# A change to a kernel

A Trainium2 kernel in Tile. Each change is traced through the code before it is run; then its result is given, and at the end why.

## The inputs

From the reference program:

~~~python
D_MODEL = 1024
BATCH = 1
SEQ = 1024
DEPTH = 1
SSM_WIDTH = D_MODEL // 2
SSM_GROUP = 16
SSM_GROUPS = SSM_WIDTH // SSM_GROUP
SSM_STATE = 64
SSM_CHUNK_MAX = 512
DT_MIN = 1e-3
DT_MAX = 1e-1
ATTN_HEADS = 8
HEAD_DIM = 64
ATTN_WIDTH = ATTN_HEADS * HEAD_DIM
IDX_HEADS = 8
IDX_DIM = 64
IDX_SCALE = (IDX_HEADS * IDX_DIM) ** -0.5
TOPK_MAX = 256
Q_BLOCK = 128
RMS_EPS = 1e-6
IN_WIDTHS = (
    SSM_WIDTH,
    SSM_WIDTH,
    ATTN_WIDTH,
    HEAD_DIM,
    HEAD_DIM,
    ATTN_WIDTH,
    IDX_HEADS * IDX_DIM,
    IDX_DIM,
    IDX_HEADS,
    D_MODEL,
    D_MODEL,
)
IN_COLS = sum(IN_WIDTHS)
IN_SPLITS = tuple(int(s) for s in np.cumsum(IN_WIDTHS)[:-1])
kernel_name = "hybrid_s5_dsa_gated_parallel"
_drawn_inputs = setup_inputs
def setup_inputs(seed: int = 0) -> dict:
    key = jax.random.key(seed)
    ks = jax.random.split(key, 20)
    f32 = jnp.float32
    G, N, P = SSM_GROUPS, SSM_STATE, SSM_GROUP
    def nrm(k, shape, std):
        return jax.random.normal(k, shape, f32) * std
    n_idx = jnp.arange(N, dtype=f32)
    return {
        "x": nrm(ks[0], (BATCH, SEQ, D_MODEL), 1.0),
        "c": nrm(ks[1], (BATCH, D_MODEL), 1.0),
        "norm_g": 1.0 + nrm(ks[2], (DEPTH, D_MODEL), 0.02),
        "w_mod": nrm(ks[3], (DEPTH, D_MODEL, 3 * D_MODEL), 0.5 * D_MODEL ** -0.5),
        "b_mod": nrm(ks[4], (DEPTH, 3 * D_MODEL), 0.01),
        "w_in": nrm(ks[5], (DEPTH, D_MODEL, IN_COLS), D_MODEL ** -0.5),
        "a_re": -0.5 + nrm(ks[6], (DEPTH, G, N), 0.01),
        "a_im": math.pi * n_idx + nrm(ks[7], (DEPTH, G, N), 0.01),
        "b_re": nrm(ks[8], (DEPTH, G, N, P), (2 * P) ** -0.5),
        "b_im": nrm(ks[9], (DEPTH, G, N, P), (2 * P) ** -0.5),
        "c_re": nrm(ks[10], (DEPTH, G, P, N), N ** -0.5),
        "c_im": nrm(ks[11], (DEPTH, G, P, N), N ** -0.5),
        "d_skip": nrm(ks[12], (DEPTH, SSM_WIDTH), 1.0),
        "log_dt": jax.random.uniform(ks[13], (DEPTH, G), f32,
                                     minval=math.log(DT_MIN), maxval=math.log(DT_MAX)),
        "w_glu": nrm(ks[14], (DEPTH, SSM_WIDTH, 2 * SSM_WIDTH), SSM_WIDTH ** -0.5),
        "b_glu": nrm(ks[15], (DEPTH, 2 * SSM_WIDTH), 0.01),
        "w_a_o": nrm(ks[16], (DEPTH, SSM_WIDTH, D_MODEL), SSM_WIDTH ** -0.5),
        "w_b_o": nrm(ks[17], (DEPTH, ATTN_WIDTH, D_MODEL), ATTN_WIDTH ** -0.5),
        "w_out": nrm(ks[18], (DEPTH, D_MODEL, D_MODEL), D_MODEL ** -0.5),
        "final_g": 1.0 + nrm(ks[19], (D_MODEL,), 0.02),
    }
def setup_inputs(seed=0):
    import zlib
    import numpy as np
    out = dict(_drawn_inputs(seed))
    spreads = {}
    factors = {'norm_g': 8.0,
     'b_mod': 8.0,
     'a_re': 64.0,
     'a_im': 64.0,
     'b_re': 64.0,
     'b_im': 64.0,
     'c_re': 64.0,
     'c_im': 64.0,
     'log_dt': 64.0,
     'b_glu': 58.521,
     'final_g': 7.936}
    for name, (base, spread) in spreads.items():
        noise = np.random.default_rng([zlib.crc32(name.encode()), seed]).standard_normal(out[name].shape)
        drawn = base * np.exp(spread * noise) if base else spread * noise
        out[name] = __import__('jax').numpy.asarray(drawn.astype(out[name].dtype))
    for name, factor in factors.items():
        out[name] = (out[name] * factor).astype(out[name].dtype)
    return out
~~~

## The kernel

This version passes the check below. Parts that the changes do not touch are left out, as marked.

~~~python
import math
from contextlib import ExitStack
import concourse.bass as bass
import concourse.tile as tile
from concourse import mybir
from concourse.masks import make_identity
from concourse._compat import with_exitstack
F32 = mybir.dt.float32
F32R = mybir.dt.float32r
BF = mybir.dt.bfloat16
I32 = mybir.dt.int32
AF = mybir.ActivationFunctionType
OP = mybir.AluOpType
AX = mybir.AxisListType
PSUM = bass.MemoryType.PSUM
DRAM = bass.MemoryType.DRAM
D = 1024
L = 1024
NT = L // 128
ND = D // 128
IDX_SCALE = 512.0 ** -0.5
TOPK = 256
EPS = 1e-6
NEG = -3.0e38
XA, ZA, Q, K, V, ZB, QI, KI, WI, GA, GB = (
    0, 512, 1024, 1536, 1600, 1664, 2176, 2688, 2752, 2760, 3784)
@with_exitstack
def tile_hybrid(ctx, tc, x, c, norm_g, w_mod, b_mod, w_in, a_re, a_im, b_re, b_im,
                c_re, c_im, d_skip, log_dt, w_glu, b_glu, w_a_o, w_b_o, w_out,
                final_g, out):
    nc = tc.nc
    x, norm_g, w_mod, b_mod, w_in = x[0], norm_g[0], w_mod[0], b_mod[0], w_in[0]
    a_re, a_im, b_re, b_im, c_re, c_im = (t[0] for t in (a_re, a_im, b_re, b_im, c_re, c_im))
    d_skip, log_dt, w_glu, b_glu = d_skip[0], log_dt[0], w_glu[0], b_glu[0]
    w_a_o, w_b_o, w_out, out = w_a_o[0], w_b_o[0], w_out[0], out[0]
    def f32(ap):
        return ap.bitcast(F32)
    const = ctx.enter_context(tc.tile_pool(name="const", bufs=1))
    wpool = ctx.enter_context(tc.tile_pool(name="wpool", bufs=2))
    stage = ctx.enter_context(tc.tile_pool(name="stage", bufs=3))
    hpool = ctx.enter_context(tc.tile_pool(name="hpool", bufs=1))
    psd = ctx.enter_context(tc.tile_pool(name="psd", bufs=2, space=PSUM))
    ps_a = ctx.enter_context(ExitStack())
    ps1 = ps_a.enter_context(tc.tile_pool(name="ps1", bufs=5, space=PSUM))
    spill = ctx.enter_context(tc.tile_pool(name="spill", bufs=1, space=DRAM))
    def bank(name):
        return ps1.tile([128, 512], F32, name=name, tag="b1")
    dense = [0, 3]
    def dense_bank(name):
        dense[0] += 1
        if dense[0] % dense[1] == 2:
            return ps1.tile([128, 512], F32, name=name, tag="d3", bufs=1)
        return psd.tile([128, 512], F32, name=name, tag="d")
    ident = const.tile([128, 128], F32, name="ident")
    make_identity(nc, ident)
    ones = const.tile([128, 1], F32, name="ones")
    nc.gpsimd.memset(ones, 1.0)
    def staged(name, dtype=F32, shape=(128, L)):
        return stage.tile(list(shape), dtype, name=name, tag="sg")
    def split(src, hi, lo, hi_eng=None, lo_eng=None):
        (hi_eng or nc.scalar.copy)(hi, src)
        (lo_eng or nc.vector).tensor_sub(lo, src, f32(hi))
    def order(later, earlier):
        tc.add_manual_dep(later.ins, earlier.ins.name, mybir.DependencyInfo(
            mybir.DependencyClass.NoSync, mybir.DependencyReason.DATA), reason="order")
    def rstd_of(t, n=1):
        a, b, y, r = (t[:, i * n:(i + 1) * n] for i in range(4))
        nc.vector.tensor_scalar(a, a, 1.0 / D, EPS, op0=OP.mult, op1=OP.add)
        nc.scalar.sqrt(b, a)
        nc.vector.reciprocal(y, b)
        if n == 1:
            nc.vector.scalar_tensor_tensor(b, y, a, y, op0=OP.mult, op1=OP.mult)
        else:
            nc.vector.tensor_mul(b, y, y)
            nc.vector.tensor_mul(b, b, a)
        nc.vector.tensor_scalar(b, b, -0.5, 1.5, op0=OP.mult, op1=OP.add)
        nc.vector.tensor_mul(r, y, b)
        return r
    first = []
    def behind(inst):
        if first:
            order(inst, first[-1])
    def load_w(src, c0, ncols, nkt, name, early=True, rows=None):
        with tc.high_priority() if early else ExitStack():
            raw = wpool.tile([128, nkt, ncols], F32, name=name + "_w", tag="wraw")
            cols_ = src[:, c0:c0 + ncols]
            if rows:
                for kt in range(nkt):
# ... lines 89 to 92 left out
            hi = wpool.tile([128, nkt, ncols], F32R, name=name + "_wh", tag="whi")
            lo = wpool.tile([128, nkt, ncols], F32R, name=name + "_wl", tag="wlo")
# ... lines 95 to 98 left out
    def pace(lead, number):
        Pace.lead, Pace.number, Pace.done = lead, number, 0
    def paced(inst):
        if Pace.done < Pace.number:
            after = Pace.lead[Pace.done * len(Pace.lead) // Pace.number]
            order(inst, after)
            Pace.done += 1
    def three(ps, wh, wl, rh, rl, first, last):
        paced(nc.tensor.matmul(ps, wh, rh, start=first, stop=False))
        paced(nc.tensor.matmul(ps, wh, rl, start=False, stop=False))
        mm = nc.tensor.matmul(ps, wl, rh, start=False, stop=last)
        paced(mm)
        return mm
    def parts(n, name):
        return ([hpool.tile([128, L], F32R, name=f"{name}_{e}{k}", tag=f"h_{e}{k}") for k in range(n)]
                for e in ("hi", "lo"))
    def project(src, c0, m, rh, rl, nkt, name, early=True, pieces=(0, 1), rows=None):
        wh, wl = load_w(src, c0, m, nkt, name, early, rows)
        for j in pieces:
            sl = slice(512 * j, 512 * j + 512)
            ps = dense_bank(f"{name}_ps")
            for kt in range(nkt):
                three(ps[:m], wh[:, kt], wl[:, kt], rh[kt][:, sl], rl[kt][:, sl],
                      kt == 0, kt == nkt - 1)
            yield ps[:m], sl
    T = 8
    yds = []
    qd = spill.tile([8, 128, L], F32, name="qd")
    kd = spill.tile([2, 128, L], F32, name="kd")
    vd = spill.tile([64, L], F32, name="vd")
    zad = spill.tile([4, 128, L], F32, name="zad")
    zbd = spill.tile([4, 128, L], F32, name="zbd")
    gad = spill.tile([ND, 128, L], F32, name="gad")
    gated = spill.tile([1, D], F32, name="gated")
    gbd = spill.tile([ND, 128, L], F32, name="gbd")
    s5 = ctx.enter_context(ExitStack())
    p2 = s5.enter_context(tc.tile_pool(name="p2a", bufs=1))
    with ExitStack() as st:
        p0 = st.enter_context(tc.tile_pool(name="p0", bufs=2))
        rows = p0.tile([32, 128], F32, name="rows", bufs=1)
        x_sb, wm, wq = [], [], []
        def load_x(t):
            x_sb.append(p0.tile([128, D], F32, name=f"x_sb{t}", tag="x_sb", bufs=8))
            nc.sync.dma_start(x_sb[t], x[128 * t:128 * t + 128])
        def load_mod(dt):
            wq.append(p0.tile([128, 384], F32, name=f"wq{dt}", tag="wq", bufs=3))
            nc.sync.dma_start(wq[dt], w_in[128 * dt:128 * dt + 128, QI:QI + 384])
            wm.append(p0.tile([128, ND, 2, 128], F32, name=f"wm{dt}", tag="wm", bufs=3))
            for s in range(2):
                dma = nc.sync.dma_start(wm[dt][:, :, s], w_mod[:, 1024 * s + 128 * dt:1024 * s + 128 * dt + 128].rearrange(
                    "(kt p) m -> p kt m", p=128))
            return dma
# ... lines 151 to 164 left out
        cols = const.tile([128, 32], F32, name="cols")
        nc.vector.tensor_copy(cols, ps[:, :32])
        sc = const.tile([128, 8], F32, name="sc")
        tanh = nc.scalar.activation(sc, cols[:, 0:8], AF.Tanh, scale=0.5)
        nc.vector.scalar_tensor_tensor(sc, sc, 1.0, cols[:, 0:8], op0=OP.add, op1=OP.mult)
        nc.vector.tensor_scalar_mul(sc, sc, 0.5)
        root = const.tile([128, 1], F32, name="root")
        order(nc.scalar.sqrt(root, ones), tanh)
        xT = [staged(f"xT{k}") if k < 2 else hpool.tile([128, L], F32, name=f"xT{k}", tag=f"h_lo{k}")
              for k in range(ND)]
        def turn(half):
            for t2 in range(4 * half, 4 * half + 4, 2):
                stat = p0.tile([128, 8], F32, name=f"st{t2}", tag="st", bufs=4)
                for t in (t2, t2 + 1):
                    junk = p0.tile([128, D], BF, name=f"junk{t}", tag="junk", bufs=1)
                    nc.scalar.activation(junk, x_sb[t], AF.Square, accum_out=stat[:, t - t2:t - t2 + 1])
                rstd = rstd_of(stat, 2)
                for t in (t2, t2 + 1):
# ... lines 183 to 194 left out
        def summed(dt):
            acc = p0.tile([128, 2, 128], F32, name=f"acc{dt}", tag="acc", bufs=2)
            ac2 = p0.tile([128, 2, 2, 128], F32, name=f"ac2{dt}", tag="ac2", bufs=2)
            ac3 = p0.tile([128, 2, 128], F32, name=f"ac3{dt}", tag="ac3", bufs=2)
# ... lines 199 to 202 left out
            for kt in (5, 6):
                nc.gpsimd.tensor_mul(ac2[:, kt - 5], wm[dt][:, kt],
                                     sc[:, kt:kt + 1, None].to_broadcast([128, 2, 128]))
            nc.scalar.activation(ac3, wm[dt][:, 7], AF.Copy, scale=sc[:, 7:8])
            nc.gpsimd.tensor_add(ac2[:, 0], ac2[:, 0], ac2[:, 1])
            nc.gpsimd.tensor_add(ac2[:, 0], ac2[:, 0], ac3)
# ... lines 209 to 211 left out
        def modulation(dt):
            wqh[dt], wql[dt] = (p0.tile([128, 384], F32R, name=f"wq{e}{dt}", tag=f"wq{e}", bufs=3) for e in "hl")
            split(wq[dt], wqh[dt], wql[dt], lo_eng=nc.gpsimd)
            summed(dt)
            ab[dt] = t = p0.tile([128, 2], F32, name=f"ab{dt}", tag="ab", bufs=3)
            nc.vector.tensor_add(t, mp[:, 2 * dt:2 * dt + 2], cols[:, 16 + dt:32:8])
            nc.vector.scalar_tensor_tensor(t[:, 1:2], t[:, 1:2], 1.0, cols[:, 8 + dt:9 + dt],
                                           op0=OP.add, op1=OP.mult)
# ... lines 220 to 224 left out
        for dt in range(ND):
            if dt and dt + 1 < ND:
                modulation(dt + 1)
            hf = p0.tile([128, L], F32, name=f"hf{dt}", tag="hf", bufs=2)
            scale, bias = ab[dt][:, 1:2], ab[dt][:, 0:1]
            for sl in [slice(512 * j, 512 * j + 512) for j in range(2)] if dt < 2 else [slice(0, L)]:
                nc.scalar.activation(h_hi[dt][:, sl], xT[dt][:, sl], AF.Identity, scale=scale, bias=bias)
                nc.scalar.activation(hf[:, sl], xT[dt][:, sl], AF.Identity, scale=scale, bias=bias)
                last_lo = nc.vector.tensor_sub(h_lo[dt][:, sl], hf[:, sl], f32(h_hi[dt][:, sl]))
                for m in range(3):
# ... lines 235 to 240 left out
    bipool = att.enter_context(tc.tile_pool(name="bipool", bufs=1, side="right"))
    search = ctx.enter_context(ExitStack())
    scpool = search.enter_context(tc.tile_pool(name="scpool", bufs=1, side="right"))
    def halved(pss):
        return [(ps, slice(512 * j, 512 * j + 512)) for j, ps in enumerate(pss)]
    def hi_lo(parts, name, n=128):
        hi, lo = staged(name + "_th", F32R), staged(name + "_tl", F32R)
        for ps, sl in parts:
            split(ps[:n], hi[:n, sl], lo[:n, sl])
        return f32(hi), f32(lo)
    def stack_q(parts, dst_a, dst_b, name):
        hi, lo = hi_lo(parts, name)
        nc.scalar.dma_start(f32(dst_a[0:64]), hi[0:64])
        nc.scalar.dma_start(f32(dst_a[64:128]), lo[0:64])
        nc.scalar.dma_start(f32(dst_b[0:64]), lo[64:128])
        nc.scalar.dma_start(f32(dst_b[64:128]), hi[64:128])
    def stack_k(parts, dst_h, dst_l, name):
        hi, lo = hi_lo(parts, name, 64)
        for o in (0, 64):
            nc.scalar.dma_start(f32(dst_h[o:o + 64]), hi[0:64])
            nc.scalar.dma_start(f32(dst_l[o:o + 64]), lo[0:64])
    def chunks(w):
        n = w if w <= 512 else w // 2
        return [(o, n) for o in range(0, w, n)]
    groups = ((7, 5, 3), (6, 4, 2))
    score, bias = {}, {}
    for i in range(NT):
        w = 128 * (i + 1)
        bias[i] = bipool.tile([128, w], BF, name=f"bias{i}")
        if i >= 2:
            score[i] = scpool.tile([128, w], F32, name=f"score{i}")
    least, most = (scpool.tile([128, 6], F32, name=n) for n in ("least", "most"))
    leads = []
    with ExitStack() as st:
        p1 = st.enter_context(tc.tile_pool(name="p1", bufs=1, reuse_waits="tile"))
        qs = p1.tile([128, 8, L], F32R, name="qi_s")
        ks = p1.tile([128, 2, L], F32R, name="ki_s")
        for m in range(3):
            stack_q(halved(qps[m]), qs[:, 2 * m], qs[:, 2 * m + 1], f"qi{m}")
        def small(name):
            return p2.tile([128, 48], F32, name=name)
        par = {}
        for nm, src in (("ar", a_re), ("ai", a_im)):
            rw = p1.tile([48, 128], F32, name=nm + "_rows", bufs=1)
# ... lines 285 to 297 left out
        sg, nsg = (p2.tile([128, 1], F32, name=n) for n in ("sg", "nsg"))
# ... lines 299 to 301 left out
        MAGIC = 12582912.0
        th, mag, n_ = small("th"), small("mag"), small("n_")
        e0, e1, ei = small("e0"), small("e1"), p2.tile([128, 48], I32, name="ei")
        def exp_(v):
            start = nc.vector.tensor_scalar(e0, v, 88.0, -87.0, op0=OP.min, op1=OP.max)
            nc.vector.tensor_scalar(n_, e0, 1.0 / math.log(2.0), MAGIC, op0=OP.mult, op1=OP.add)
            nc.vector.tensor_scalar(n_, n_, MAGIC, None, op0=OP.subtract)
            for cw in (0.693359375, -2.12194440e-4):
                nc.vector.scalar_tensor_tensor(e0, n_, -cw, e0, op0=OP.mult, op1=OP.add)
            nc.vector.tensor_scalar(ei, n_, 127.0, 8388608.0, op0=OP.add, op1=OP.mult)
            nc.vector.tensor_scalar_mul(e1, e0, 1.0 / 5040)
            for k in range(6, 0, -1):
                nc.vector.scalar_tensor_tensor(e1, e1, 1.0 / math.factorial(k), e0,
                                               op0=OP.add, op1=OP.mult)
            nc.vector.tensor_scalar(v, v, -87.0, None, op0=OP.is_ge)
            nc.vector.tensor_mul(v, v, f32(ei))
            nc.vector.scalar_tensor_tensor(v, e1, 1.0, v, op0=OP.add, op1=OP.mult)
# ... lines 319 to 323 left out
        nc.vector.tensor_scalar(n_, th, 1.0 / (2 * math.pi), MAGIC, op0=OP.mult, op1=OP.add)
        nc.vector.tensor_scalar(n_, n_, MAGIC, None, op0=OP.subtract)
        for cw in (6.28125, 0.0019350051879882812, 3.019916050e-07):
            nc.vector.scalar_tensor_tensor(th, n_, -cw, th, op0=OP.mult, op1=OP.add)
        nc.vector.tensor_scalar(th, th, 3.1415925, -3.1415925, op0=OP.min, op1=OP.max)
        sn, cs = small("sn"), small("cs")
        nc.scalar.activation(sn, th, AF.Sin)
        nc.scalar.activation(cs, th, AF.Sin, scale=0.5)
        nc.vector.tensor_mul(cs, cs, cs)
        nc.vector.tensor_scalar(cs, cs, -2.0, 1.0, op0=OP.mult, op1=OP.add)
# ... lines 334 to 346 left out
        nc.vector.scalar_tensor_tensor(t1, abr, -1.0, ai, op0=OP.add, op1=OP.mult)
        nc.vector.tensor_sub(cid, cid, t1)
        nc.vector.tensor_mul(cid, cid, den)
        nc.vector.tensor_scalar_mul(cid, cid, sg)
        pr, pi = (p2.tile([128, 32, 9], F32, name=n) for n in ("pr", "pi"))
        nc.vector.memset(pr[:, :, 0], 1.0)
        nc.vector.memset(pi[:, :, 0], 0.0)
        nc.vector.tensor_copy(pr[:, :, 1], abr[:, 0:32])
        nc.vector.tensor_copy(pi[:, :, 1], abi[:, 0:32])
        for k in (1, 2, 4):
            s_, d_ = slice(1, k + 1), slice(k + 1, 2 * k + 1)
            ur, ui = (p1.tile([128, 32, k], F32, name=f"{n}{k}", tag=n, bufs=1) for n in ("ur", "ui"))
            kr = pr[:, :, k:k + 1].to_broadcast([128, 32, k])
            ki = pi[:, :, k:k + 1].to_broadcast([128, 32, k])
            nc.vector.tensor_mul(ur, pi[:, :, s_], ki)
            nc.vector.tensor_mul(ui, pi[:, :, s_], kr)
            nc.vector.tensor_mul(pr[:, :, d_], pr[:, :, s_], kr)
            nc.vector.tensor_mul(pi[:, :, d_], pr[:, :, s_], ki)
            nc.vector.tensor_sub(pr[:, :, d_], pr[:, :, d_], ur)
            nc.vector.tensor_add(pi[:, :, d_], pi[:, :, d_], ui)
        prr, pir = (p2.tile([128, 32, 8], F32, name=n) for n in ("prr", "pir"))
        for s in range(T):
            nc.gpsimd.tensor_copy(prr[:, :, s], pr[:, :, 7 - s])
            nc.vector.tensor_scalar_mul(pir[:, :, s], pi[:, :, 7 - s], sg)
        wi = staged("wi")
        def with_wi(parts):
            for ps, sl in parts:
                yield ps, sl
                nc.scalar.copy(wi[64:72, sl], ps[64:72])
        stack_k(with_wi(project(w_in, KI, 72, h_hi, h_lo, ND, "ki", early=False)),
                ks[:, 0], ks[:, 1], "ki")
        stack_q(project(w_in, QI + 384, 128, h_hi, h_lo, ND, "qi3", early=False),
                qs[:, 6], qs[:, 7], "qi3")
        gsum = p1.tile([128, D], F32, name="gsum")
        for m in range(2 * ND):
            sl, kt = slice(512 * (m % 2), 512 * (m % 2) + 512), m // 2
            t = p1.tile([128, 512], F32, name=f"wg{m}", tag="wg", bufs=2)
            nc.sync.dma_start(t, w_mod[128 * kt:128 * kt + 128, 2048:3072][:, sl])
            b = sc[:, kt:kt + 1].to_broadcast([128, 512])
            if kt == 0:
                nc.gpsimd.tensor_mul(gsum[:, sl], t, b)
            else:
                nc.gpsimd.tensor_mul(t, t, b)
                nc.gpsimd.tensor_add(gsum[:, sl], gsum[:, sl], t)
        ps = bank("wi_ps")
        for i in range(2, NT):
            nc.tensor.transpose(ps[:, 8 * i:8 * i + 8], wi[64:72, 128 * i:128 * i + 128],
                                ident[64:72, 64:72])
        wi_t = p1.tile([128, NT, 8], F32, name="wi_t")
        nc.vector.tensor_copy(wi_t[:, 2:].rearrange("p i h -> p (i h)"), ps[:, 16:64])
        for i in groups[0] + groups[1]:
            w = 128 * (i + 1)
            for h in range(8):
                for o, n in chunks(w):
                    ps = bank(f"s{i}_{h}_{o}")
                    for e in range(2):
                        mm = nc.tensor.matmul(ps[:, :n], qs[:, h, 128 * i:128 * i + 128],
                                              ks[:, e, o:o + n], start=e == 0, stop=e == 1)
                    leads.append(mm)
                    r = p1.tile([128, 512], F32, name=f"r{i}_{h}_{o}", tag="r", bufs=3)
                    nc.scalar.activation(r[:, :n], ps[:, :n], AF.Relu, scale=IDX_SCALE)
                    dst = score[i][:, o:o + n]
                    if h == 0:
                        nc.vector.tensor_scalar_mul(dst, r[:, :n], wi_t[:, i, 0:1])
                    else:
                        nc.vector.scalar_tensor_tensor(dst, r[:, :n], wi_t[:, i, h:h + 1], dst,
                                                       op0=OP.mult, op1=OP.add)
            nc.vector.tensor_reduce(least[:, i - 2:i - 1], score[i], axis=AX.X, op=OP.min)
            nc.vector.tensor_reduce(most[:, i - 2:i - 1], score[i], axis=AX.X, op=OP.max)
            nc.gpsimd.affine_select(score[i][:, 128 * i:], score[i][:, 128 * i:],
                                    pattern=[[-1, 128]], compare_op=OP.is_ge, fill=NEG,
                                    base=0, channel_multiplier=1)
        for j in range(2):
            ps = bank(f"gate{j}")
            nc.tensor.matmul(ps[0:1], ones, gsum[:, 512 * j:512 * j + 512], start=True, stop=True)
            b = p1.tile([128, 512], F32, name=f"bgate{j}", tag="wg", bufs=2)[0:1]
            sl = slice(512 * j, 512 * j + 512)
            nc.sync.dma_start(b, b_mod[2048:3072].rearrange("(o d) -> o d", o=1)[:, sl])
            nc.vector.tensor_add(b, b, ps[0:1])
            nc.scalar.activation(b, b, AF.Copy, scale=0.25)
            nc.scalar.dma_start(gated[:, sl], b)
    pace(leads, 120)
    uds = []
    for m in range(4):
        xs = staged(f"xs{m}", F32, (128, T, 128))
        for ps, sl in project(w_in, XA + 128 * m, 128, h_hi, h_lo, ND, f"xa{m}", early=m > 1):
            nc.scalar.copy(xs[:, :, sl.start // T:sl.stop // T], ps.rearrange("p (c s) -> p s c", s=T))
        ud = spill.tile([8, 16, T, 128], F32, name=f"ud{m}")
        nc.scalar.dma_start(ud.rearrange("g p s c -> (g p) s c"), xs)
        uds.append(ud)
    p2a = p2
    p2 = s5.enter_context(tc.tile_pool(name="p2b", bufs=1, reuse_waits="tile"))
    def tmp(shape, name):
        return p2.tile(shape, F32, name=name, tag="tmp", bufs=3)
    def prep(shape, name):
        return p2.tile(shape, F32, name=name, tag="prep", bufs=2)
    bx, by, cx, cy = (p2a.tile([128, 32, 16], F32, name=n) for n in ("bx", "by", "cx", "cy"))
    b_s, b_w = tmp([128, 32, 16], "b_s"), tmp([128, 32, 16], "b_w")
    for o, (e0, e1) in ((0, (b_re, b_im)), (64, (b_im, b_re))):
        nc.scalar.dma_start(b_s[o:o + 64], e0.rearrange("g n p -> n g p"))
        nc.scalar.dma_start(b_w[o:o + 64], e1.rearrange("g n p -> n g p"))
    cb = crd[:, 0:32].rearrange("p (g o) -> p g o", o=1).to_broadcast([128, 32, 16])
    ib = cid[:, 0:32].rearrange("p (g o) -> p g o", o=1).to_broadcast([128, 32, 16])
    u, v = prep([128, 32, 16], "bu"), prep([128, 32, 16], "bv")
    nc.gpsimd.tensor_mul(bx, b_s, cb)
    nc.gpsimd.tensor_mul(u, b_w, ib)
    nc.gpsimd.tensor_add(bx, bx, u)
    nc.gpsimd.tensor_mul(by, b_w, cb)
    nc.gpsimd.tensor_mul(v, b_s, ib)
    nc.gpsimd.tensor_sub(by, by, v)
    for dst, e0, e1, nm in ((cx, c_re, c_im, "cxr"), (cy, c_im, c_re, "cyr")):
        rw = tmp([128, 4, 128], nm)
        for o, e in ((0, e0), (64, e1)):
            nc.scalar.dma_start(rw[:, :, o:o + 64], e.rearrange("(k g) p n -> (g p) k n", k=4))
        ps = bank(nm + "_ps")
        for k in range(4):
            nc.tensor.transpose(ps[:, 128 * k:128 * k + 128], rw[:, k], ident)
        flat = dst.rearrange("p g q -> p (g q)")
        nc.scalar.activation(flat, ps, AF.Copy, scale=nsg if dst is cx else -1.0)
    rw = p2a.tile([32, 16], F32, name="dsk_r")
    nc.scalar.dma_start(rw, d_skip.rearrange("(g p) -> g p", p=16))
    ps = bank("dsk_ps")
    nc.tensor.transpose(ps[:16, :32], rw, ident[:32, :32])
    dsk = p2a.tile([16, 32], F32, name="dsk")
    nc.vector.tensor_copy(dsk, ps[:16, :32])
    pm = mag[:, 32:48]
    wrot = p2.tile([128, 7, 2, 16], F32, name="wrot")
    def square(dr, di, r, i, name):
        u = tmp([128, 16], name)
        nc.vector.tensor_mul(u, i, i)
        nc.vector.scalar_tensor_tensor(di, r, 2.0, i, op0=OP.mult, op1=OP.mult)
        nc.vector.tensor_mul(dr, r, r)
        nc.vector.tensor_sub(dr, dr, u)
# ... lines 480 to 487 left out
    def rotation(j0):
        ct, st_ = (p2.tile([128, 8, 128], F32, name=f"{n}{j0}", tag=n) for n in ("ct", "sn_t"))
# ... lines 490 to 505 left out
    mks = [p2.tile([128, 4, T, 16], F32, name=f"mk{e}") for e in range(2)]
    for mk in mks:
        nc.gpsimd.memset(mk, 0.0)
    for m in range(4):
        u_sb = p2.tile([128, 8, 128], F32, name=f"u{m}", tag="u", bufs=2)
        nc.scalar.dma_start(u_sb, uds[m].rearrange("g p s c -> (p s) g c"))
        yd = spill.tile([T, 16, 8, 128], F32, name=f"yd{m}")
        for half in range(2):
# ... lines 514 to 517 left out
            def bk(ap):
                return ap[:, gs, None].to_broadcast([128, 4, 16, T])
            def bp(ap):
                return ap[:, gs, :, None].to_broadcast([128, 4, 16, T])
            nc.gpsimd.tensor_mul(mt, bk(prr), bp(bx))
            nc.gpsimd.tensor_mul(mu, bk(pir), bp(by))
            nc.gpsimd.tensor_add(mt, mt, mu)
            en = p2.tile([128, 4, 9, 16], F32, name=f"en{q}", tag="en", bufs=2)
            eu = prep([128, 4, T, 16], f"eu{q}")
            bt = lambda ap: ap[:, gs, 1:9, None].to_broadcast([128, 4, T, 16])
            bq = lambda ap: ap[:, gs, None].to_broadcast([128, 4, T, 16])
            nc.gpsimd.tensor_copy(en[:, :, 0], cx[:, gs])
            nc.gpsimd.tensor_mul(en[:, :, 1:9], bt(pr), bq(cx))
# ... lines 531 to 536 left out
            mi = p2.tile([128, 4, 128], F32, name=f"mi{q}", tag="mi", bufs=1)
# ... lines 538 to 543 left out
            ks_ = p2.tile([16, 4, T, 16], F32, name=f"k{q}", tag="kk", bufs=1)
            nc.scalar.copy(ks_.rearrange("p g t q -> p (g t q)"), ps[:16])
            dg = p2.tile([16, 4, 16], F32, name=f"dg{q}", tag="dg", bufs=1)
# ... lines 547 to 557 left out
            sp = p2.tile([128, 2, 2, 128], F32, name=f"sp{q}", tag="sp", bufs=2)
# ... lines 559 to 564 left out
            jr = slice(2 * (q % 4), 2 * (q % 4) + 2)
            cj, sj = ct[:, jr], sn_t[:, jr]
            cj2 = cj.rearrange("p (o j) c -> p o j c", o=1).to_broadcast([128, 2, 2, 128])
            sj2 = sj.rearrange("p (o j) c -> p o j c", o=1).to_broadcast([128, 2, 2, 128])
            d0 = p2.tile([128, 2, 2, 128], F32, name=f"d0{q}", tag="d0", bufs=1)
# ... lines 570 to 585 left out
            hs = p2.tile([128, 4, 128], F32, name=f"hs{q}", tag="hs", bufs=1)
# ... lines 587 to 591 left out
            ps = bank(f"y{q}_ps")
            for g in range(4):
                o = ps[:, 128 * g:128 * g + 128]
                nc.tensor.matmul(o, mk[:, g].rearrange("p t q -> p (t q)"), us[:, g],
                                 start=True, stop=False)
                nc.tensor.matmul(o, en[:, g, 1:9].rearrange("p t q -> p (t q)"), hs[:, g],
                                 start=False, stop=True)
            yg = p2.tile([128, 4, 128], F32, name=f"yg{q}", tag="yg", bufs=1)
            nc.scalar.activation(yg.rearrange("p g c -> p (g c)"), ps, AF.Gelu_apprx_tanh)
            nc.scalar.dma_start(yd[:, :, 4 * half:4 * half + 4].rearrange("t p g c -> (t p) g c"), yg)
        yds.append(yd)
    pace([], 0)
    rows2 = const.tile([8, 128], F32, name="rows2")
    nc.scalar.dma_start(rows2, b_glu.rearrange("(r d) -> r d", d=128))
    ps = bank("rows2_ps")
    nc.tensor.transpose(ps[:, :8], rows2, ident[:8, :8])
    bg = const.tile([128, 8], F32, name="bg")
    nc.vector.tensor_copy(bg, ps[:, :8])
    nc.vector.tensor_scalar_mul(bg[:, 4:8], bg[:, 4:8], 0.5)
    for m in range(4):
        stack_q(project(w_in, Q + 128 * m, 128, h_hi, h_lo, ND, f"q{m}"), qd[2 * m], qd[2 * m + 1], f"q{m}")
    t = staged("vraw")
    def with_v(parts):
        for ps, sl in parts:
            nc.scalar.copy(t[64:128, sl], ps[64:128])
            yield ps, sl
    stack_k(with_v(project(w_in, K, 128, h_hi, h_lo, ND, "kv")), kd[0], kd[1], "k")
    nc.scalar.dma_start(vd, t[64:128])
    def gates(c0, ms, dst, silu, name):
        for m in ms:
            t = staged(f"{name}s{m}")
            for ps, sl in project(w_in, c0 + 128 * m, 128, h_hi, h_lo, ND, f"{name}{m}"):
                nc.scalar.activation(t[:, sl], ps, AF.Tanh, scale=0.5)
                if silu:
                    nc.vector.scalar_tensor_tensor(t[:, sl], t[:, sl], 1.0, ps, op0=OP.add, op1=OP.mult)
            nc.scalar.dma_start(dst[m], t)
    gates(GA, range(ND), gad, False, "ga")
    gates(GB, range(2), gbd, False, "gb")
    gates(ZB, range(3), zbd, True, "zb")
    dense[:] = 0, 1
    gates(ZB, (3,), zbd, True, "zb")
    s5.close()
    for i in range(2):
        nc.gpsimd.memset(bias[i], 0.0)
        nc.gpsimd.affine_select(bias[i][:, 128 * i:], bias[i][:, 128 * i:],
                                pattern=[[-1, 128]], compare_op=OP.is_ge, fill=NEG,
                                base=0, channel_multiplier=1)
    sepool = search.enter_context(tc.tile_pool(name="sepool", bufs=1, side="right"))
    def scr(name, dtype=F32, n=6):
        return sepool.tile([128, n], dtype, name=name)
    def count(src, at, op, dst, name, dtype=BF):
        w = src.shape[1]
        j = sepool.tile([128, L], dtype, name=name, tag="cj" if dtype == BF else "cf", bufs=2)[:, :w]
        nc.vector.tensor_scalar(j, src, at, None, op0=op, op1=OP.add, accum_out=dst)
        return j
    STEPS = 12
    half = scr("half", n=STEPS + 2)
    for n in range(STEPS + 2):
        nc.gpsimd.memset(half[:, n:n + 1], 0.5 ** n)
    below, ranks = scr("below", n=1), scr("ranks", n=8)
    nc.gpsimd.memset(below, 0.5 - TOPK)
    for n in range(8):
        nc.gpsimd.memset(ranks[:, n:n + 1], float(TOPK - 1 - n))
    cge, cgt, at = scr("cge"), scr("cgt"), scr("at")
    best = sepool.tile([128, 6, 8], F32, name="best")
    step = sepool.tile([128, 6, STEPS + 2], F32, name="step")
    nc.vector.tensor_sub(most, most, least)
    nc.vector.tensor_mul(step, most[:, :, None].to_broadcast([128, 6, STEPS + 2]),
                         half[:, None].to_broadcast([128, 6, STEPS + 2]))
    mids, sides = ([[sepool.tile([128, 3], F32, name=f"{n}{g}", tag=f"{n}{g}", bufs=2)
                     for _ in range(STEPS + 1)] for g in range(2)] for n in ("mid", "side"))
    for g, tiles in enumerate(groups):
        for n, i in enumerate(tiles):
            nc.scalar.activation(mids[g][0][:, n:n + 1], least[:, i - 2:i - 1], AF.Identity,
                                 bias=step[:, i - 2, 1:2])
    for b in range(STEPS):
        for g, tiles in enumerate(groups):
            cnt = sepool.tile([128, 3], F32, name=f"cnt{g}_{b}", tag=f"cnt{g}", bufs=2)
            for n, i in enumerate(tiles):
                count(score[i], mids[g][b][:, n:n + 1], OP.is_gt, cnt[:, n:n + 1], f"cj{i}_{b}")
            nc.scalar.activation(sides[g][b], cnt, AF.Sign, bias=below)
            for n, i in enumerate(tiles):
                nc.scalar.activation(mids[g][b + 1][:, n:n + 1], sides[g][b][:, n:n + 1], AF.Identity,
                                     scale=step[:, i - 2, b + 2:b + 3], bias=mids[g][b][:, n:n + 1])
    for g, tiles in enumerate(groups):
        for n, i in enumerate(tiles):
            e = slice(i - 2, i - 1)
            nc.scalar.activation(sides[g][STEPS][:, n:n + 1], mids[g][STEPS][:, n:n + 1], AF.Identity,
                                 bias=step[:, i - 2, STEPS + 1:])
            w = 128 * (i + 1)
            j = count(score[i], sides[g][STEPS][:, n:n + 1], OP.is_gt, cgt[:, e], f"cj{i}_h", F32)
            nc.vector.scalar_tensor_tensor(j, j, NEG, score[i], op0=OP.mult, op1=OP.add)
            nc.vector.max(best[:, i - 2], j)
            nc.vector.scalar_tensor_tensor(best[:, i - 2], ranks, cgt[:, e], best[:, i - 2],
                                           op0=OP.is_equal, op1=OP.mult, accum_out=at[:, e])
            j = count(score[i], at[:, e], OP.is_ge, cge[:, e], f"cj{i}_g")
            nc.scalar.activation(bias[i], j, AF.Copy, scale=-NEG, bias=NEG)
    good = scr("good", n=6)
    sound = scr("sound", n=1)
    nc.vector.tensor_scalar(good, cge, float(TOPK), None, op0=OP.is_equal, op1=OP.add, accum_out=sound)
    flag = bank("flag_ps")
    nc.tensor.matmul(flag[0:1, 0:1], sound, ones, start=True, stop=True)
    rows_ok = scr("rows_ok", I32, 1)
    nc.vector.tensor_copy(rows_ok[0:1], flag[0:1, 0:1])
    found = nc.vector.value_load(rows_ok[0:1, 0:1])
    with tc.If(found < 6 * 128):
        bits = scr("bits", I32, 31)
        for b in range(31):
            nc.vector.memset(bits[:, b:b + 1], 1 << b)
        thr, d, cnt, need = scr("thr", I32), scr("d", I32), scr("cntb"), scr("need")
        for i in score:
            count(score[i], 0.0, OP.is_ge, cnt[:, i - 2:i - 1], f"cj{i}_s")
        nc.vector.tensor_scalar(thr, cnt, TOPK - 0.5, -1.0, op0=OP.is_lt, op1=OP.mult)
        nc.vector.tensor_tensor(thr, thr, bits[:, 30:31].to_broadcast([128, 6]), op=OP.bitwise_xor)
        for b in range(30, -1, -1):
            for i in score:
                e = slice(i - 2, i - 1)
                count(score[i], f32(thr[:, e]), OP.is_ge, cnt[:, e], f"cj{i}_b{b}")
            nc.vector.tensor_scalar(d, cnt, TOPK - 0.5, float(1 << b), op0=OP.is_lt, op1=OP.mult)
            nc.vector.tensor_tensor(thr, d, thr, op=OP.bitwise_xor)
            if b:
                nc.vector.tensor_tensor(thr, thr, bits[:, b - 1:b].to_broadcast([128, 6]), op=OP.bitwise_xor)
        for i in score:
            e, w = slice(i - 2, i - 1), 128 * (i + 1)
            tv = f32(thr[:, e])
            count(score[i], tv, OP.is_gt, cnt[:, e], f"cj{i}_t")
            nc.vector.tensor_scalar(need[:, e], cnt[:, e], -1.0, float(TOPK), op0=OP.mult, op1=OP.add)
            eq = sepool.tile([128, L], BF, name=f"eq{i}", tag="cj", bufs=2)[:, :w]
            cum = sepool.tile([128, L], F32, name=f"cum{i}", tag="cf", bufs=2)[:, :w]
            nc.vector.tensor_scalar(eq, score[i], tv, None, op0=OP.is_equal)
            nc.vector.tensor_tensor_scan(cum, eq, eq, 0.0, op0=OP.add, op1=OP.bypass)
            nc.vector.scalar_tensor_tensor(cum, cum, need[:, e], eq, op0=OP.is_le, op1=OP.mult)
            nc.vector.scalar_tensor_tensor(cum, score[i], tv, cum, op0=OP.is_gt, op1=OP.add)
            nc.vector.tensor_scalar(bias[i], cum, -NEG, NEG, op0=OP.mult, op1=OP.add)
    search.close()
    ps_a.close()
    bpool = ctx.enter_context(tc.tile_pool(name="bpool", bufs=1, reuse_waits="tile"))
    kpool = att.enter_context(tc.tile_pool(name="kpool", bufs=1, side="right", reuse_waits="tile"))
    b_hi = bpool.tile([128, 4, L], F32R, name="b_hi", tag="bh")
    b_lo = bpool.tile([128, 4, L], F32R, name="b_lo", tag="bl")
    leads = []
    with ExitStack() as st:
        p5 = st.enter_context(tc.tile_pool(name="p5", bufs=2, reuse_waits="tile"))
        psl, pst, psv = (st.enter_context(tc.tile_pool(name=n, bufs=2, space=PSUM))
                         for n in ("psl", "pst", "psv"))
        ks = kpool.tile([128, 2, L], F32R, name="k_s")
        nc.sync.dma_start(f32(ks), kd.rearrange("e p n -> p e n"))
        vs = kpool.tile([128, NT, 128], F32R, name="v_s")
        vt = p5.tile([128, L], F32, name="vt", tag="S", bufs=8)
        nc.sync.dma_start(vt[0:64], vd)
        ps = psl.tile([128, 512], F32, name="v_ps", tag="l")
        for j in range(NT):
            nc.tensor.transpose(ps[:, 64 * j:64 * j + 64], vt[0:64, 128 * j:128 * j + 128],
                                ident[:64, :64])
        pv = ps.rearrange("p (j d) -> p j d", j=NT)
        split(pv, vs[:, :, 0:64], vs[:, :, 64:128])
        qts, szs, Ss = {}, {}, {}
        def probs(i, g):
            w = 128 * (i + 1)
            if g == 0:
                qts[i] = p5.tile([128, 8, 128], F32R, name=f"qt{i}", tag="qt")
                nc.sync.dma_start(f32(qts[i]), qd[:, :, 128 * i:128 * i + 128].rearrange("h p n -> p h n"))
            qt = qts[i]
            for e2 in range(2):
                stt = p5.tile([128, 5, 2], F32, name=f"stt{i}_{g}_{e2}", tag="stt", bufs=4)
                mx, mx2, nm, sm, rc = (stt[:, e] for e in range(5))
                for j in range(2):
                    S = p5.tile([128, L], F32, name=f"S{i}_{g}_{e2}{j}", tag="S", bufs=8)
                    Ss[i, g, 2 * e2 + j] = S
                    for ci, (o, n) in enumerate(chunks(w)):
                        ps = psl.tile([128, 512], F32, name=f"l{i}_{g}_{e2}_{j}_{o}", tag="l")
# ... lines 763 to 766 left out
                        nc.vector.tensor_tensor_reduce(
                            out=S[:, o:o + n], in0=ps[:, :n], in1=bias[i][:, o:o + n],
                            scale=1.0, scalar=NEG, op0=OP.add, op1=OP.max,
                            accum_out=(mx, mx2)[ci][:, j:j + 1])
                        if not (e2 and j and o + n == w):
                            yield
# ... lines 773 to 776 left out
                for j in range(2):
                    nc.scalar.activation(S2[j], S2[j], AF.Exp, scale=0.125,
                                         bias=nm[:, j:j + 1], accum_out=sm[:, j:j + 1])
                nc.vector.reciprocal(rc, sm)
                for j in range(2):
                    nc.vector.tensor_scalar_mul(S2[j], S2[j], rc[:, j:j + 1])
            yield
        def turned(i, g, kb):
            ps = pst.tile([128, 512], F32, name=f"pt{i}_{g}_{kb}", tag="pt")
            for j in range(4):
                mm = nc.tensor.transpose(ps[:, 128 * j:128 * j + 128],
                                         Ss[i, g, j][:, 128 * kb:128 * kb + 128], ident)
            leads.extend([mm] * (4, 4, 3, 2, 2, 2, 2, 2)[i])
            ph = p5.tile([128, 512], F32R, name=f"ph{i}_{g}_{kb}", tag="ph")
            pl = p5.tile([128, 512], F32R, name=f"pl{i}_{g}_{kb}", tag="pl")
            split(ps, ph, pl)
            return ph, pl
        pvs = {}
        def weighted(i, g, kb, ph, pl):
            tok = slice(128 * i, 128 * i + 128)
            if kb == 0:
                pvs[i, g] = psv.tile([128, 512], F32, name=f"pv{i}_{g}", tag="pv")
                if g == 0:
                    szs[i] = p5.tile([128, 4, 128], F32, name=f"szb{i}", tag="szb", bufs=1)
# ... lines 801 to 805 left out
            if kb == i:
                a, b = slice(64 * g, 64 * g + 64), slice(64 - 64 * g, 128 - 64 * g)
                t = p5.tile([128, 4, 128], F32, name=f"pvt{i}_{g}", tag="pvt", bufs=1)
# ... lines 809 to 814 left out
        for _ in probs(*steps[0]):
            pass
        held = None
        for n, (i, g) in enumerate(steps):
            nxt = list(steps[n + 1:n + 2])
# ... lines 820 to 822 left out
            for kb in range(i + 1):
                new = (i, g, kb, *turned(i, g, kb))
                while done < n_l * min(1.0, 1.6 * (kb + 1) / (i + 1)):
                    next(gen, None)
                    done += 1
                if held:
# ... lines 829 to 843 left out
        for m in range(4):
# ... lines 845 to 848 left out
            for ps, sl in project(w_glu, 512 + 128 * m, 128, y_hi, y_lo, 4, f"glb{m}", rows="(g p)"):
                nc.scalar.activation(sb[:, sl], ps, AF.Tanh, scale=0.5, bias=bg[:, 4 + m:5 + m])
                nc.vector.scalar_tensor_tensor(z[:, sl], sb[:, sl], 1.0, z[:, sl], op0=OP.add, op1=OP.mult)
            for ps, sl in project(w_glu, 128 * m, 128, y_hi, y_lo, 4, f"gla{m}", rows="(g p)"):
                nc.vector.scalar_tensor_tensor(z[:, sl], ps, bg[:, m:m + 1], z[:, sl], op0=OP.add, op1=OP.mult)
                split(z[:, sl], z_hi[m][:, sl], z_lo[m][:, sl])
        def slot(name, tag, dtype=F32R):
            return hpool.tile([128, L], dtype, name=name, tag=tag)
# ... lines 857 to 868 left out
        def merge(m, pieces):
            g = staged(f"gm{m}_{pieces[0]}")
            o = slice(512 * pieces[0], 512 * pieces[-1] + 512)
            nc.sync.dma_start(g[:, o], gbd[m][:, o])
            for ps, sl in project(w_b_o, 128 * m, 128, bh, bl, 4, f"bo{m}", pieces=pieces):
                nc.vector.scalar_tensor_tensor(g[:, sl], g[:, sl], 1.0, ps, op0=OP.add, op1=OP.mult)
                nc.vector.scalar_tensor_tensor(g[:, sl], m1[m][:, sl], 0.5, g[:, sl],
                                               op0=OP.mult, op1=OP.add)
                split(g[:, sl], m_hi[m][:, sl], m_lo[m][:, sl])
# ... lines 878 to 881 left out
    p7 = ctx.enter_context(tc.tile_pool(name="p7", bufs=1, reuse_waits="tile"))
    gate = p7.tile([128, D], F32, name="gate")
# ... lines 884 to 886 left out
    for k, (m, pieces) in enumerate(steps):
        if m == 4:
            m_hi[m], m_lo[m] = (p7.tile([128, L], F32R, name=f"m_{e}{m}") for e in ("hi", "lo"))
# ... lines 890 to 892 left out
        wo_h[k], wo_l[k] = (p7.tile([128, D], F32R, name=f"wo_{e}{k}") if k < 7 else slot(f"wo_{e}{k}", M1[n])
                            for e, n in (("h", 3), ("l", 7)))
        t = wpool.tile([128, D], F32, name=f"wo{k}", tag="wraw")
# ... lines 896 to 898 left out
    pso = ctx.enter_context(tc.tile_pool(name="pso", bufs=6, space=PSUM))
    fg = bpool.tile([128, D], F32, name="fg", tag="bl")
    nc.sync.dma_start(fg, final_g.rearrange("(o d) -> o d", o=1).to_broadcast([128, D]))
    xy = bpool.tile([128, 4, D], F32, name="xy", tag="bh")
    for t in range(NT):
# ... lines 904 to 906 left out
        stat = const.tile([128, 8], F32, name=f"fs{t}", tag="fs", bufs=2)
        pieces = [(0, 512), (512, 512)] if t < NT - 1 else [(0, 512), (512, 256), (768, 256)]
        for n, (o, w) in enumerate(pieces):
            sl = slice(o, o + w)
            ps = pso.tile([128, 512], F32, name=f"o{t}_ps", tag="o")
# ... lines 912 to 915 left out
            nc.vector.tensor_add(y[:, sl], y[:, sl], xr[:, sl])
            nc.scalar.activation(xr[:, sl], y[:, sl], AF.Square, accum_out=stat[:, 4 + n:5 + n])
        nc.vector.tensor_add(stat[:, 0:1], stat[:, 4:5], stat[:, 5:6])
        if t < NT - 1:
# ... lines 920 to 922 left out
        else:
# ... lines 924 to 926 left out
            rstd = rstd_of(stat)
            nc.scalar.activation(y[:, a], y[:, a], AF.Copy, scale=rstd)
            nc.scalar.dma_start(out[tok, a], y[:, a])
            nc.vector.scalar_tensor_tensor(y[:, b], y[:, b], rstd, fg[:, b], op0=OP.mult, op1=OP.mult)
            nc.sync.dma_start(out[tok, b], y[:, b])
_INS = ["x", "c", "norm_g", "w_mod", "b_mod", "w_in", "a_re", "a_im", "b_re", "b_im", "c_re",
        "c_im", "d_skip", "log_dt", "w_glu", "b_glu", "w_a_o", "w_b_o", "w_out", "final_g"]
_OUTS = [((1, 1024, 1024), "float32")]
def kernel(**inputs):
# ... lines 936 to 942 left out
    for name in _INS:
        a = _np.ascontiguousarray(inputs[name])
        arrays[f"in_{name}_dram"] = a
        args.append(nc.dram_tensor(f"in_{name}_dram", a.shape, _mybir.dt.from_np(a.dtype),
                                   kind="ExternalInput").ap())
    for i, (shape, dtype) in enumerate(_OUTS):
        dt = _mybir.dt.from_np(_np.dtype(dtype))
        args.append(nc.dram_tensor(f"out_{i}_dram", shape, dt, kind="ExternalOutput").ap())
# ... lines 951 to 955 left out
~~~

## The check

Each version is built for the chip and then run in the instruction-level simulator with its race detector on. The run must end, and the outputs must be finite and agree with the reference within bounds. A version can fail by a data race, a semaphore race, a deadlock, NaN or inf, wrong values, a read of memory that it has not written, or a refusal by the build. The simulator fills memory that was never written with NaN and refuses most reads of bytes that still belong to an earlier tile. Tile gives a tile its slot at its first write; tiles of one tag take their slots in the order in which the code first writes them, while other ready work may be reordered; a deadlock over slots is found when the kernel is built. The race detector takes semaphore waits and drains, with what follows from them, as order. Queue order serves between TensorE's matmuls and transposes, except in the row-tile case below; on another engine it does not order a compute instruction's write after an earlier compute instruction's read, whatever the distance. It also counts as data races, when nothing orders them, two engines on one PSUM bank and 32-partition quadrant, reads included; two matmuls from different row tiles of one tiling mode into one bank and quadrant; and two Pool instructions in which different Q7 cores both read or both write the same 16 partitions, the cores being counted from each operand's start partition. A wait on an engine's compute instruction covers its earlier compute instructions. Most reads of SBUF or PSUM bytes last written under another tensor's name are refused, padding included.

## Change 1, to the kernel above

~~~diff
--- before.py
+++ after.py
@@ -22,6 +22,7 @@
 TOPK = 256
 EPS = 1e-6
 NEG = -3.0e38
+LOW = -1.0e30
 XA, ZA, Q, K, V, ZB, QI, KI, WI, GA, GB = (
     0, 512, 1024, 1536, 1600, 1664, 2176, 2688, 2752, 2760, 3784)
 @with_exitstack
@@ -407,7 +408,7 @@
                     nc.scalar.activation(r[:, :n], ps[:, :n], AF.Relu, scale=IDX_SCALE)
                     dst = score[i][:, o:o + n]
                     if h == 0:
-                        nc.vector.tensor_scalar_mul(dst, r[:, :n], wi_t[:, i, 0:1])
+                        nc.vector.tensor_scalar(dst, r[:, :n], wi_t[:, i, 0:1], 0.0, op0=OP.mult, op1=OP.add)
                     else:
                         nc.vector.scalar_tensor_tensor(dst, r[:, :n], wi_t[:, i, h:h + 1], dst,
                                                        op0=OP.mult, op1=OP.add)
@@ -652,8 +653,8 @@
     nc.gpsimd.memset(below, 0.5 - TOPK)
     for n in range(8):
         nc.gpsimd.memset(ranks[:, n:n + 1], float(TOPK - 1 - n))
-    cge, cgt, at = scr("cge"), scr("cgt"), scr("at")
-    best = sepool.tile([128, 6, 8], F32, name="best")
+    cgt = scr("cgt")
+    best = sepool.tile([128, 12, 8], F32, name="best")
     step = sepool.tile([128, 6, STEPS + 2], F32, name="step")
     nc.vector.tensor_sub(most, most, least)
     nc.vector.tensor_mul(step, most[:, :, None].to_broadcast([128, 6, STEPS + 2]),
@@ -679,16 +680,21 @@
             nc.scalar.activation(sides[g][STEPS][:, n:n + 1], mids[g][STEPS][:, n:n + 1], AF.Identity,
                                  bias=step[:, i - 2, STEPS + 1:])
             w = 128 * (i + 1)
-            j = count(score[i], sides[g][STEPS][:, n:n + 1], OP.is_gt, cgt[:, e], f"cj{i}_h", F32)
-            nc.vector.scalar_tensor_tensor(j, j, NEG, score[i], op0=OP.mult, op1=OP.add)
-            nc.vector.max(best[:, i - 2], j)
-            nc.vector.scalar_tensor_tensor(best[:, i - 2], ranks, cgt[:, e], best[:, i - 2],
-                                           op0=OP.is_equal, op1=OP.mult, accum_out=at[:, e])
-            j = count(score[i], at[:, e], OP.is_ge, cge[:, e], f"cj{i}_g")
-            nc.scalar.activation(bias[i], j, AF.Copy, scale=-NEG, bias=NEG)
+            g_ = count(score[i], sides[g][STEPS][:, n:n + 1], OP.is_gt, cgt[:, e], f"cj{i}_h")
+            j = sepool.tile([128, L], F32, name=f"j{i}", tag="cf", bufs=2)[:, :w]
+            top, out_ = best[:, 2 * i - 4], best[:, 2 * i - 3]
+            nc.vector.scalar_tensor_tensor(j, g_, NEG, score[i], op0=OP.mult, op1=OP.add)
+            nc.vector.max(top, j)
+            nc.vector.tensor_scalar(out_, ranks, cgt[:, e], NEG, op0=OP.is_lt, op1=OP.mult)
+            nc.vector.scalar_tensor_tensor(top, top, LOW, out_, op0=OP.max, op1=OP.add)
+            nc.vector.match_replace(j, top, j, -NEG)
+            nc.vector.scalar_tensor_tensor(g_, j, -0.5 * NEG, g_, op0=OP.is_ge, op1=OP.max)
+            nc.scalar.activation(bias[i], g_, AF.Copy, scale=-NEG, bias=NEG)
     good = scr("good", n=6)
     sound = scr("sound", n=1)
-    nc.vector.tensor_scalar(good, cge, float(TOPK), None, op0=OP.is_equal, op1=OP.add, accum_out=sound)
+    nc.vector.tensor_scalar(good, cgt, TOPK - 0.5, None, op0=OP.is_lt)
+    nc.vector.scalar_tensor_tensor(good, least, LOW, good, op0=OP.is_gt, op1=OP.mult)
+    nc.vector.scalar_tensor_tensor(good, cgt, TOPK - 8.5, good, op0=OP.is_gt, op1=OP.mult, accum_out=sound)
     flag = bank("flag_ps")
     nc.tensor.matmul(flag[0:1, 0:1], sound, ones, start=True, stop=True)
     rows_ok = scr("rows_ok", I32, 1)
~~~

### Trace

1. The hunks in order.
 - A new module constant, `LOW = -1.0e30`.
 - Head 0 of the score loop: `tensor_scalar_mul` becomes `tensor_scalar` with mult by `wi_t[:, i, 0:1]` and an add of 0.0. The destination is the same `score[i][:, o:o + n]`.
 - Search scratch: `cge` and `at` go, `cgt` stays, and `best` grows from [128, 6, 8] to [128, 12, 8].
 - Selection per tile: the first `count` now writes BF (tag `cj`) and the F32 `j{i}` takes tag `cf`. The rank-equal pick, the second count and the bias from it give way to `max`, a rank mask, `match_replace`, a merge into `g_`, and the bias from `g_`.
 - Soundness: `cge == TOPK` is replaced by three tests on `cgt` and `least`. `sound` and the rest stay.

2. Head 0. `nc.vector.tensor_scalar(dst, r[:, :n], wi_t[:, i, 0:1], 0.0, op0=OP.mult, op1=OP.add)` has one F32 pointer scalar and one immediate, which VectorE takes. Its readers and writers are unchanged. A zero from Relu times a negative weight is -0.0, and adding 0.0 makes it +0.0. Later heads compute `r * w + dst`, and -0.0 + +0.0 is +0.0, so no score is -0.0. That matters for a bitwise match later.

3. Removed names. `cge` and `at` were used in the selection loop and in `good`, and both places are rewritten. The branch under `tc.If` uses `cnt`, `thr`, `need`, `d` and `bits`, none of them removed.
 Space: `best` grows by 192 bytes per partition and two [128, 6] F32 tiles leave, so growth is small. Indices `2 * i - 4` and `2 * i - 3` give 0 and 1 at i = 2, 6 and 7 at i = 5, and 10 and 11 at i = 7. All are inside 12, and no two tiles share a row.

4. Slots. Each tile of the loop first writes one `cj` tile (`g_`, by the count) and then one `cf` tile (`j{i}`, by `scalar_tensor_tensor`). Each tag has two slots.
 - First trip, i = 7: the `cj` slot follows the last search counts, whose junk nobody reads. `cf` is fresh.
 - Third trip, i = 3: `cj` waits for ScalarE's bias read of i = 7's `g_`, which depends only on earlier work. `cf` waits for i = 7's merge, also earlier.
 - Last trip, i = 2: the same shape.
 Could a slot wait on something later? No holder in the loop outlives its own trip. The tag sizes stay [128, L] BF and F32. No cycle follows.

5. Unwritten bytes. `g_` is the slice `[:, :w]` that `count` returns, written over all of w. `j` is `[:, :w]` and is written in full by `scalar_tensor_tensor(j, g_, NEG, score[i], ...)`. `top` is written in full by `max`, and `out_` by `tensor_scalar` over 8 entries. `ranks` was memset for all 8 columns. `cgt[:, e]` gets all six columns because `groups` covers 7, 5, 3, 6, 4, 2. Each read has an earlier writer under the same tile name.

6. Values in `j`. Where `g_` is 1, `j` is NEG + score. The fp32 spacing near 3e38 is 2^104, about 2e31, so an ordinary score is absorbed and `j` is exactly NEG. Where `g_` is 0 the product is -0.0 and `j` is the score, with +0.0 kept. A causally masked score is NEG and is not above a finite side, so `g_` is 0 there and `j` is NEG. The sum never reaches -6e38, so no infinity appears.

7. Rank mask. `ranks` holds 255 down to 248. With `cgt` = 250, six more elements are needed. `ranks < 250` is true for 249 and 248, the last two, so six entries stay. With 248, none is masked and eight stay. With 255, seven are masked and one stays. The arithmetic agrees with a top 256.

8. `nc.vector.scalar_tensor_tensor(top, top, LOW, out_, op0=OP.max, op1=OP.add)`: a kept entry becomes value + -0.0, its own bits. A masked entry becomes value + NEG, which rounds to exactly NEG. LOW + NEG also gives NEG, since 1e30 is under half the spacing of 1e31.
 Does a masked entry then match a future column in `match_replace`? `j` does hold NEG in masked columns. It also holds NEG at the `cgt` positions with `g_` = 1, and those lie at columns no later than the row, before every masked column. With `cgt` = c between 248 and 255 there are c - 248 masked entries, at most 7, and at least 248 such positions ahead of the future ones. With one first occurrence taken per entry, every NEG hit falls on an element already selected.
 The Trainium skill names the MATCH_VALUE_LOAD plus MATCH_REPLACE_8 pair but does not say how equal values are handled. One replacement per listed value is what eight match values imply. If every occurrence were replaced, future columns would be admitted and the result would be wrong. This is the assumption that carries most weight.

9. Could a kept entry be LOW and find no match? Tiles i >= 2 have rows of at least 257 causal columns, and 256 - c needed elements remain below the side, so each kept entry is a real score. Tied scores give two equal entries and take the two earliest occurrences. The fallback also takes ties by position, through its `cum` scan, so the two agree.

10. Merge. `match_replace(j, top, j, -NEG)` writes 3e38 in place, at the same addresses and step, with an SBUF data input and an 8-wide list. `scalar_tensor_tensor(g_, j, -0.5 * NEG, g_, op0=OP.is_ge, op1=OP.max)` gives 1 only at 3e38, since scores are far under 1.5e38, and keeps the earlier ones. `g_` holds 0 or 1 exactly in BF. The bias is then 1 * 3e38 - 3e38 = 0, or NEG, and both are finite in BF, as the old bias was.

11. Operand rules. Everything is in SBUF and starts at partition 0, so no inputs sit in different quadrants. `scalar_tensor_tensor` with mixed BF and F32 also appears in the fallback with `eq` and `cum`. `max` gets at least 384 columns. No PSUM access or Pool instruction is added.

12. Same-engine ordering. Several new VectorE instructions each read the one before (`top`, `out_`, `j`, `g_`). The Trainium skill warns that a same-engine read after write through SBUF needs a wait. All of these are tracked tiles, and Tile emits those waits. ScalarE's read of `g_` and its later reuse are tracked the same way.

13. Soundness. `good` is `cgt < 255.5`, times `least > LOW`, times `cgt > 247.5`, so `cgt` lies in 248 to 255. `least` is reduced before `affine_select` and only `most` is overwritten, so `least` is finite. `accum_out=sound` on `scalar_tensor_tensor`: does it sum? The old `at` relied on a sum of one nonzero entry. With a sum, 6 per row over 128 rows gives 768 and the branch is skipped. Were it a product, 128 would send the kernel to the exact fallback, which reads an untouched `score`. Values are right either way.

14. Weighing. No race, slot cycle, unwritten read or illegal operand was found. The riskiest new access is `match_replace` with repeated NEG entries. It closes on `scalar_tensor_tensor(g_, j, -0.5 * NEG, g_, op0=OP.is_ge, op1=OP.max)`, because the first NEG positions already have `g_` = 1. The remaining doubt is the treatment of duplicates. The forecast is a pass.

Verdict before the run: it passes the check (chance of passing: 83 in 100).

### Result

The version passed the check. It also gave the right result on a Trainium2 chip.

## Why change 1 passed

A near version produced NaN or inf:

~~~text
NonfiniteError: best_3996 has 21 nonfinite elements, 2.05078125%
~~~

From that version to this one:

~~~diff
--- before.py
+++ after.py
@@ -23,4 +23,5 @@
 EPS = 1e-6
 NEG = -3.0e38
+LOW = -1.0e30
 XA, ZA, Q, K, V, ZB, QI, KI, WI, GA, GB = (
     0, 512, 1024, 1536, 1600, 1664, 2176, 2688, 2752, 2760, 3784)
@@ -686,5 +687,5 @@
             nc.vector.max(top, j)
             nc.vector.tensor_scalar(out_, ranks, cgt[:, e], NEG, op0=OP.is_lt, op1=OP.mult)
-            nc.vector.tensor_add(top, top, out_)
+            nc.vector.scalar_tensor_tensor(top, top, LOW, out_, op0=OP.max, op1=OP.add)
             nc.vector.match_replace(j, top, j, -NEG)
             nc.vector.scalar_tensor_tensor(g_, j, -0.5 * NEG, g_, op0=OP.is_ge, op1=OP.max)
@@ -693,4 +694,5 @@
     sound = scr("sound", n=1)
     nc.vector.tensor_scalar(good, cgt, TOPK - 0.5, None, op0=OP.is_lt)
+    nc.vector.scalar_tensor_tensor(good, least, LOW, good, op0=OP.is_gt, op1=OP.mult)
     nc.vector.scalar_tensor_tensor(good, cgt, TOPK - 8.5, good, op0=OP.is_gt, op1=OP.mult, accum_out=sound)
     flag = bank("flag_ps")
~~~

The fragile place is the masked half of `top`. `nc.vector.max(top, j)` takes the eight largest of `j`, and `j` is NEG at every selected column and every future column. Row 256 has 257 causal columns. With `cgt` = 255 only two real scores remain, so six of its eight entries are NEG.

`out_` is NEG where `ranks` is below `cgt`, so those entries are masked too. The near version's `nc.vector.tensor_add(top, top, out_)` forms -3.0e38 + -3.0e38, which overflows fp32 to -inf.

The message fits: 21 elements at 2.05078125% is 21 of 1024, one 128 by 8 slice. If `cgt` is 255 in rows 256 to 261 (likely, not printed), the NEG entries number 6+5+4+3+2+1 = 21, in tile 2.

The new line lifts `top` to LOW first. LOW + NEG rounds to NEG, because half the fp32 spacing at 3e38 is about 1e31, and a kept entry has the bits of a real score. The deciding rule is fp32 range, from the code's constants; the message confirms it. The added `least` test sends rows with scores at or below LOW to the exact fallback.

The trace in hindsight. The forecast was right.

Step 8 decided it: it worked out that LOW + NEG gives NEG. It did not say that without the clamp a masked NEG entry would become -6e38, so the real purpose of the line went unnamed. Step 6 tested overflow only for `j`, where its claim holds, and step 14 called `match_replace` the riskiest access.

Step 8's one replacement per listed value was a guess. The passing results do not contradict it, but they test it only if the fallback branch was skipped, which is not printed. Step 13 left open whether `accum_out` sums; the pass does not settle that, since the fallback would also give right values.

To carry over. When a selection adds a large negative sentinel as a mask to values that may already hold that sentinel, check that the sum stays within fp32, starting with the rows that have the fewest real candidates.
